# A change to a kernel

A Trainium2 kernel in raw Bass. Each change is traced through the code before it is run; then its result is given, and at the end why.

## The inputs

From the reference program:

~~~python
D_MODEL = 1024
BATCH = 1
SEQ = 512
DEPTH = 2
SSM_GROUP = 16
N_GROUPS = D_MODEL // SSM_GROUP
SSM_STATE = 64
DT_MIN = 1e-3
DT_MAX = 1e-1
N_HEADS = 8
QK_NOPE = 128
QK_ROPE = 64
V_HEAD = 128
Q_LORA = 384
KV_LORA = 256
ROPE_THETA = 10000.0
Q_BLOCK = 128
SM_SCALE = (QK_NOPE + QK_ROPE) ** -0.5
NEG_INF = -1e30
D_FF = 4 * D_MODEL
N_A_LAYERS = DEPTH // 2
N_B_LAYERS = DEPTH - N_A_LAYERS
DN_ALPHA = (2 * DEPTH) ** 0.25
DN_BETA = (8 * DEPTH) ** -0.25
LN_EPS = 1e-5
RMS_EPS = 1e-6
CHUNK = 64
N_KV_HEADS = 2
HEAD_DIM = 64
ATTN_WIDTH = N_HEADS * HEAD_DIM
ROPE_DIM = HEAD_DIM // 4
ROPE_THETA_2 = 500000.0
N_IDX_HEADS = 4
IDX_DIM = 64
TOPK_MAX = 256
SGU_CHUNK = 128
SGU_GROUPS = 8
SGU_WIDTH = D_MODEL - ATTN_WIDTH
SGU_GROUP_DIM = SGU_WIDTH // SGU_GROUPS
D_FF_2 = -(-(8 * D_MODEL) // (3 * 256)) * 256
PLE_DIM = 256
ALPHA = (2 * DEPTH) ** 0.25
BETA = (8 * DEPTH) ** -0.25
Q_COLS = N_HEADS * HEAD_DIM
KV_COLS = N_KV_HEADS * HEAD_DIM
IK_COLS = IDX_DIM
def setup_inputs(seed=0):
    out = dict(first_inputs(seed))
    for name, value in second_inputs(seed + 1).items():
        if name != "x":
            out[name + "_2"] = value
    return out
def setup_inputs(seed=0):
    import zlib
    import numpy as np
    out = dict(_drawn_inputs(seed))
    spreads = {}
    factors = {'ssm_lam_re': 64.0,
     'ssm_lam_im': 39.944,
     'ssm_log_dt': 40.568,
     'ssm_b_re': 53.68,
     'ssm_b_im': 54.608,
     'ssm_c_re': 54.0,
     'ssm_c_im': 54.256,
     'kv_norm_g': 8.0,
     'q_norm_g': 8.0,
     'sgu_b_2': 22.421,
     'sgu_ln_g_2': 90.073,
     'sgu_ln_b_2': 92.844}
    for name, (base, spread) in spreads.items():
        noise = np.random.default_rng([zlib.crc32(name.encode()), seed]).standard_normal(out[name].shape)
        drawn = base * np.exp(spread * noise) if base else spread * noise
        out[name] = __import__('jax').numpy.asarray(drawn.astype(out[name].dtype))
    for name, factor in factors.items():
        out[name] = (out[name] * factor).astype(out[name].dtype)
    return out
~~~

## The kernel

This version passes the check below. Parts that the changes do not touch are left out, as marked.

~~~python
import math
from contextlib import ExitStack
import concourse.bass as bass
from concourse import mybir
F32 = mybir.dt.float32
F32R = mybir.dt.float32r
I32 = mybir.dt.int32
BF16 = mybir.dt.bfloat16
ALU = mybir.AluOpType
ACT = mybir.ActivationFunctionType
AX = mybir.AxisListType
P = 128
D = 1024
S = 512
TT = S // P
KD = D // P
# ... lines 17 to 24 left out
NC = S // L
Q = G // 2
NH, NOPE, ROPE, VH, QL, KVL = 8, 128, 64, 128, 384, 256
# ... lines 28 to 34 stand in the diff
SB = (0, 1, 6, 7)
CAP = 2048
NEG = -1.0e30
# ... lines 38 to 43 left out
def stages_of(w):
# ... lines 45 to 47 left out
    def add(name, n, cols, parts):
# ... lines 49 to 60 left out
        at = 0
# ... lines 62 to 70 left out
    def relu_mlp(l):
        for half in range(2):
            c0 = half * FF1 // 2
# ... lines 74 to 79 left out
    for c in range(2):
        add("kv_b", 1, 2048, lambda j, c=c: [(k * 1024, rows(w["kv_w_b"], k, 1, 1024 * c, 1024)) for k in range(2)])
    for c in range(4):
        add("q_b", 1, 1152, lambda j, c=c: [(0, rows(w["q_w_b"][0], 0, 2, 384 * c, 384)),
                                            (768, rows(w["q_w_b"][0], 2, 1, 384 * c, 384))])
    for n in range(2):
        token("attn_o", w["attn_w_o"][0], 0, KD, 512 * n, 512)
# ... lines 87 to 93 stand in the diff
        for n in range(2):
            token("ple", w["w_ple_2"][l], 0, 2, 512 * n, 512)
# ... lines 96 to 101 left out
def two_blocks(nc, w, out, last=99):
# ... lines 103 to 105 left out
    with ExitStack() as ctx:
        sems = {}
        def sem(name):
            if name not in sems:
                sems[name] = ctx.enter_context(nc.semaphore(name))
            return sems[name]
        base = -(-nc.sbuf_base // 32) * 32
        KB = 1024
        def at(name, kb, shape, dt=F32):
            return nc.alloc_sbuf_tensor_at(name, shape, dt, offset=base + int(kb * KB))
# ... lines 116 to 120 left out
        xh = at("xh", 64, [P, KD, S], F32R)
        xl = at("xl", 80, [P, KD, S], F32R)
        lnp = at("lnp", 96, [P, 2, D])
        rt = at("rt", 104, [P, 1024])
        ft = at("ft", 108, [P, 1024])
        ident = at("ident", 112, [P, 240])
# ... lines 127 to 131 left out
        cos1 = at("cos1", 115.5, [P, TT, 32])
        sin1 = at("sin1", 116, [P, TT, 32])
        cos2 = at("cos2", 116.5, [P, TT, 8])
        sin2 = at("sin2", 116.625, [P, TT, 8])
# ... lines 136 to 147 left out
        bsT = at("bsT", 119.9375, [P, SGG])
        ustep = at("ustep", 120, [P, P])
        nmr = at("nmr", 120.5, [P, TT])
        AR = 120.75
# ... lines 152 to 179 left out
        ckv = at("ckv", AR, [P, TT, KVL + ROPE])
        cq = at("cq", AR + 5, [P, TT, QL])
        krd = at("krd", AR + 11, [P, TT, 2 * ROPE])
# ... lines 183 to 195 left out
        qT = at("qT", AR, [P, 4, S])
        kT = at("kT", AR + 8, [P, 2, S])
        qiT = at("qiT", AR + 12, [P, 2, S])
        kiT = at("kiT", AR + 16, [P, S])
        kvq = at("kvq", AR + 18, [P, TT, 512])
        qtok = at("qtok", AR + 26, [P, TT, 512])
        gu = at("gu", AR + 34, [P, TT, 512])
        vs = at("vs", AR + 42, [P, TT, 512])
        kiw = at("kiw", AR + 50, [P, TT, 68])
        kid = at("kid", AR + 52, [P, TT, 128])
        kdd = at("kdd", AR + 54, [P, TT, 256])
        mask = at("mask", AR + 58, [P, TT, S], BF16)
# ... lines 208 to 214 stand in the diff
        bsn = at("bsn", AR + 84, [SGG, P])
        pin = at("pin", AR + 64, [P, TT, PLE])
        pTh = at("pTh", AR + 68, [P, 2, S], F32R)
        pTl = at("pTl", AR + 72, [P, 2, S], F32R)
        plt = at("plt", AR + 76, [P, TT, 512])
        ps = ctx.enter_context(nc.psum_tensor("ps", [P, 8, 512], F32))
# ... lines 221 to 229 left out
        b_free = [sem(f"b_free{t}") for t in range(TT)]
# ... lines 231 to 243 left out
                body(j, None)
        def xf(c):
# ... lines 246 to 251 stand in the diff
            for i, nm in enumerate(("ssm_lam_re", "ssm_lam_im")):
                sp.dma_start(lam[:, i, :].rearrange("q (a p) -> q a p", a=2),
                             w[nm][0].rearrange("(q a) p -> q a p", a=2)).then_inc(sem("lam_in"), 16)
            sp.dma_start(ldt[:], w["ssm_log_dt"][0].rearrange("(q a) -> q a", a=2)).then_inc(sem("lam_in"), 16)
            for i, nm in enumerate(("ssm_c_re", "ssm_c_im")):
# ... lines 257 to 264 left out
            def load(g0, parts, cols, j, i):
# ... lines 266 to 270 left out
                for c0, src in parts(idx):
                    k, m = src.shape[1], src.shape[2]
                    dst = raw[:, s, c0:c0 + k * m].rearrange("p (k n) -> p k n", k=k)
                    sp.dma_start(dst, src).then_inc(landed[s], 16)
# ... lines 275 to 282 left out
        def _(pool):
            seq = sem("pool_seq")
            n = [0]
            def link(ins):
                n[0] += 1
                ins.then_inc(seq, 1)
                pool.wait_ge(seq, n[0])
            def load(dst, src, name, slow=False):
                pool.dma_start(dst, src, allow_slow_non_contiguous=slow).then_inc(sem(name), 16)
# ... lines 292 to 337 left out
            def scale_res(k):
                pool.wait_ge(sem("lnp_in"), 32 * (k + 1))
                pool.wait_ge(sem("xt_pe"), KD * (k + 1))
                for t in range(TT):
                    link(pool.tensor_tensor(res[:, t, :], res[:, t, :], lnp[:, 0, :], ALU.mult))
                    pool.tensor_tensor(res[:, t, :], res[:, t, :], lnp[:, 1, :], ALU.add).then_inc(sem("res_ok"), 1)
# ... lines 344 to 347 left out
            for l in range(2):
                k = 4 + 2 * l
                pool.wait_ge(sem("xt_lo"), KD * k)
                load(sgp[:, 0, :], w["sgu_ln_g_2"][l].partition_broadcast(P), "sgu_in")
# ... lines 352 to 363 stand in the diff
                scale_res(k)
                ln_params(k + 1)
# ... lines 366 to 368 left out
        def _(pe):
# ... lines 370 to 374 left out
            def channel_major(n, k_tiles, ah, al, first, ready=None):
                g0, a0 = st["g"], st["a"]
                def body(j, i):
                    s, pair = (g0 + j) % 2, (a0 + j) % 2
                    pe.wait_ge(lo_ready, val(g0 + j + 1, i, 2))
                    if a0 + j >= 2:
                        pe.wait_ge(dve_f, val(a0 + j - 1, i, 2))
                    for o in range(2):
                        for k in range(k_tiles):
                            if ready is not None and j == 0 and i is None and o == 0:
                                pe.wait_ge(sem("xt_lo"), ready + k + 1)
                            c = (o * k_tiles + k) * P
                            ins = mm3(ps[:, 2 * pair + o, :], whi[:, s, c:c + P], wlo[:, s, c:c + P],
                                      ah[:, k, :], al[:, k, :], k == 0, k == k_tiles - 1)
                    ins.then_inc(chunk_used, 1)
# ... lines 390 to 401 stand in the diff
                    for t in range(TT):
                        if k == 0 and st["b"] > 0:
                            pe.wait_ge(b_free[t], st["b"])
                        for q in range(m):
                            ins = mm3(ps[:, 4 + t, 0:width], ah[:, k0 + k + q, t * P:(t + 1) * P],
                                      al[:, k0 + k + q, t * P:(t + 1) * P],
                                      whi[:, s, q * width:(q + 1) * width], wlo[:, s, q * width:(q + 1) * width],
                                      k + q == 0, k + q == k_tiles - 1)
                        if k + m == k_tiles and t < TT - 1:
                            ins.then_inc(b_done, 1)
                    ins.then_inc(chunk_used, 1)
                    st["g"] += 1
                    k += m
                st["b"] += 1
            def to_channels(k):
                for t in range(TT):
                    pe.wait_ge(sem("ln_z"), TT * k + t + 1)
                    for c in range(KD // 2 if t < TT - 1 else KD):
                        for u in ([t] if c < KD // 2 else range(TT)):
# ... lines 421 to 430 stand in the diff
            pe.wait_ge(sem("lam_in"), 48)
            pe.wait_ge(sem("c_in"), 64)
            pe.wait_ge(sem("pool_const"), 1)
            pe.wait_ge(sem("ldt_wide"), 1)
            for i in range(3):
                ins = pe.transpose(ps[:, 0, i * Q:(i + 1) * Q], lam[:, i, :], ident[0:Q, 0:Q])
# ... lines 437 to 617 left out
            pe.wait_ge(sem("mla_o_lo"), NH)
            for n in range(2):
                token_major(KD, 512, xh, xl)
            to_channels(2)
            relu_mlp(3)
            to_channels(3)
# ... lines 624 to 637 stand in the diff
                        if t >= 2:
                            pe.wait_ge(sem("lg_rd"), 4 * (3 * l + t - 2) + h + 1)
# ... lines 640 to 662 stand in the diff
                        pe.wait_ge(sem("mask_ok"), TT * l + t + 1)
                    pe.matmul(o, qT[r:r + HD, h // 2, t * P:(t + 1) * P], kT[r:r + HD, h // 4, 0:(t + 1) * P],
                              start=True, stop=False)
                    return pe.matmul(o, identb[:], mask[:, t, 0:(t + 1) * P], start=False, stop=True)
                attention(nm, dsa_score, lambda h, b: kvq[:, b, 128 + (h // 4) * HD:128 + (h // 4 + 1) * HD],
# ... lines 668 to 673 left out
                pe.wait_ge(sem("xt_lo"), KD * (kx + 1))
                turn(f"pt{l}", [lambda t, c=c: pin[:, t, c * P:(c + 1) * P] for c in range(2)])
                pe.wait_ge(sem(f"pt{l}_rd"), 2)
# ... lines 677 to 687 left out
        def _(act):
            st = {"g": 0, "a": 0, "b": 0, "s": 0}
            seq = sem("act_seq")
            def link(ins):
                st["s"] += 1
                ins.then_inc(seq, 1)
                act.wait_ge(seq, st["s"])
            def split(g, i=None):
                if g >= n_chunks:
                    return
                s, n = g % 2, chunk_cols[g]
                act.wait_ge(landed[s], val(32 * (g // 2 + 1), i, 32))
                if g >= 2:
                    act.wait_ge(chunk_used, val(g - 1, i, 2))
                act.activation(whi[:, s, 0:n], raw[:, s, 0:n], ACT.Copy).then_inc(hi_ready, 1)
            def channel_major(n, kind, first):
                g0, a0 = st["g"], st["a"]
                tail = 0 if all(c == chunk_cols[g0] for c in chunk_cols[g0:g0 + n + 2]) else 2
                def body(j, i):
                    pair = (a0 + j) % 2
                    a = a0 + j
                    act.wait_ge(chunk_used, val(g0 + j + 1, i, 2))
                    if a >= 1:
                        act.wait_ge(dve_f, val(a, i, 2))
                    if kind == "relu2":
                        act.activation(rt[:], ps[:, 2 * pair:2 * pair + 2, :].rearrange("p b n -> p (b n)"),
                                       ACT.Relu).then_inc(act_r, 1)
                    elif kind == "glu":
                        act.activation(rt[:, 0:S], ps[:, 2 * pair + 1, :], ACT.Sigmoid).then_inc(act_r, 1)
                    else:
                        act.activation(rt[:, 0:S], ps[:, 2 * pair, :], ACT.Silu).then_inc(act_r, 1)
# ... lines 719 to 721 left out
                    if kind == "relu2":
                        o = hidh[:, 2 * j:2 * j + 2, :] if i is None else hidh[:, bass.ds(i * 4 + 2 * j, 2), :]
                        act.activation(o, ft[:].rearrange("p (b n) -> p b n", b=2), ACT.Copy).then_inc(act_h, 1)
                    else:
                        o = hidh[:, j:j + 1, :] if i is None else hidh[:, bass.ds(i * 2 + j, 1), :]
                        act.activation(o, ft[:, 0:S].rearrange("p (b n) -> p b n", b=1), ACT.Copy).then_inc(act_h, 1)
# ... lines 728 to 737 stand in the diff
                        if evac:
                            for t in range(TT):
                                if t < TT - 1:
                                    act.wait_ge(b_done, 3 * st["b"] + t + 1)
                                else:
                                    act.wait_ge(chunk_used, st["g"])
                                evac(t, ps[:, 4 + t, 0:width])
                        st["b"] += 1
                    if not (hold and k == k_tiles):
                        split(st["g"] + 1)
# ... lines 748 to 756 left out
            def norm(k, last=False):
                row_norms(res, TT * k, sem("ln_var"), sem("ln_sd"), sem("ln_rs"), sem("ln_z"))
                for c in range(KD if not last else 0):
                    act.wait_ge(sem("xt_f"), KD * k + c + 1)
                    act.activation(xh[:, c, :], xf(c), ACT.Copy).then_inc(sem("xt_hi"), 1)
# ... lines 762 to 767 left out
            for n in range(8):
                act.activation(xg[:, 8 * n:8 * n + 8, :].rearrange("p g (j c) -> p g j c", j=L),
                               xc[:, :, n * P:(n + 1) * P].rearrange("p j (g c) -> p g j c", g=8),
                               ACT.Copy).then_inc(sem("xg_ok"), 1)
# ... lines 772 to 777 left out
            for n in range(8):
                act.wait_ge(sem("u_pe"), n + 1)
                act.activation(uu[:, 8 * n:8 * n + 8, :], ps[:, 5 + n % 3, :].rearrange("p (g c) -> p g c", g=8),
                               ACT.Copy).then_inc(sem("u_rd"), 1)
            def mt_copy(m):
                act.wait_ge(sem("mt_pe"), m + 1)
                n = m % 8
                act.activation(mt[m // 8][:, 4 * n:4 * n + 4, :], ps[:, MB[m % 4], :].rearrange("p (q c) -> p q c", q=4),
                               ACT.Copy).then_inc(sem("mt_rd0"), 1)
            for m in range(0, 16, 2):
                mt_copy(m)
            for m in range(0, 8, 2):
                act.wait_ge(sem("s_pe"), m + 1)
                n = m % 4
                act.activation(sst[:, m // 4, 8 * n:8 * n + 8, :], ps[:, 5 + m % 2, :].rearrange("p (q c) -> p q c", q=8),
                               ACT.Copy).then_inc(sem("s_rd0"), 1)
# ... lines 794 to 801 left out
                 ang[:, 0, 128:160], ang[:, 1, 128:160]).then_inc(sem("trig_ok"), 1)
# ... lines 803 to 828 left out
            def keep(dst):
                def evac(t, src):
                    act.activation(dst(t), src, ACT.Copy).then_inc(b_free[t], 1)
                return evac
            token_major(KD, KVL + ROPE, keep(lambda t: ckv[:, t, :]))
            token_major(KD, QL, keep(lambda t: cq[:, t, :]))
            for t in range(TT):
                act.wait_ge(b_free[t], st["b"])
# ... lines 837 to 842 left out
            for n, (dst, g) in enumerate([(ckvh[:, c, :], kvg[:, c:c + 1]) for c in range(2)]
                                         + [(cqh[:, c, :], qg[:, c:c + 1]) for c in range(3)]):
                act.wait_ge(sem("lat_pe"), n + 1)
                act.activation(dst, ps[:, n % 4, :], ACT.Identity, scale=g).then_inc(sem("lat_hi"), 1)
            for c in range(2):
                st["g"] += 1
                act.wait_ge(sem("kn_pe"), c + 1)
                act.activation(kn[:, 4 * c:4 * c + 4, :], ps[:, 0:4, :], ACT.Copy).then_inc(sem("kn_rd"), 1)
                split(st["g"] + 1)
            for c in range(4):
                st["g"] += 1
                act.wait_ge(chunk_used, st["g"])
                act.activation(qrt[:, :, c * P:(c + 1) * P], ps[:, 4 + c % 2, :].rearrange("p (t n) -> p t n", t=TT),
                               ACT.Copy).then_inc(sem("qr_rd"), 1)
                split(st["g"] + 1)
            for n in range(4):
                act.wait_ge(sem("qrt_pe"), n + 1)
                act.activation(qrT[:, n, :], ps[:, n % 4, :], ACT.Copy, scale=SM_SCALE).then_inc(sem("qrt_rd"), 1)
            def attention(name, pt, per, dst):
# ... lines 862 to 869 left out
                def high(n0):
                    act.wait_ge(sem(name + "_o"), (n0 + 1) * per)
                    act.activation(xh[:, dst + n0, :], ps[:, 4 + n0 % 2, :], ACT.Copy).then_inc(sem(name + "_o_hi"), 1)
                exps(0)
                exps(1)
                for u in range(NH * TT):
# ... lines 876 to 881 left out
                    act.activation(pt[h % 2][:, 0:t + 1, t * P:(t + 1) * P],
                                   ps[:, 2 + u % 2, 0:(t + 1) * P].rearrange("p (b n) -> p b n", n=P),
                                   ACT.Copy).then_inc(sem(name + "_pt"), 1)
                    if t == 2 and h >= per and h % per == 0:
                        high(h // per - 1)
                high(NH // per - 1)
            attention("mla", pt1 + [pn1], 1, 0)
            token_major(KD, 512)
            token_major(KD, 512, hold=True)
            norm(2)
# ... lines 892 to 925 stand in the diff
                norm(kx)
                for n in range(2):
                    act.wait_ge(sem(f"pt{l}_pe"), n + 1)
                    act.activation(pTh[:, n, :], ps[:, n, :], ACT.Copy).then_inc(sem(f"pt{l}_hi"), 1)
                for n in range(2):
                    def ple_evac(t, src, n=n):
                        if n == 1:
                            act.wait_ge(sem("pg_ok"), 8 * l + t + 1)
                        act.activation(plt[:, t, :], src, ACT.Copy).then_inc(b_free[t], 1)
                    def gate_evac(t, src, n=n):
# ... lines 936 to 938 left out
                        act.activation((rt, ft)[t % 2][:, 0:512], src, ACT.Sigmoid).then_inc(sem("pg_sig"), 1)
# ... lines 940 to 948 left out
        def _(dve):
            st = {"g": 0, "a": 0, "b": 0, "s": 0}
            seq = sem("dve_seq")
            def link(ins):
                st["s"] += 1
                ins.then_inc(seq, 1)
                dve.wait_ge(seq, st["s"])
            def split(g, i=None):
                if g >= n_chunks:
                    return
                s, n = g % 2, chunk_cols[g]
                dve.wait_ge(hi_ready, val(g + 1, i, 2))
                dve.tensor_tensor(wlo[:, s, 0:n], raw[:, s, 0:n], f32(whi[:, s, 0:n]), ALU.subtract).then_inc(lo_ready, 1)
            def channel_major(n, kind, first):
                g0, a0 = st["g"], st["a"]
                tail = 0 if all(c == chunk_cols[g0] for c in chunk_cols[g0:g0 + n + 2]) else 2
                def body(j, i):
# ... lines 966 to 971 left out
                    if kind == "relu2":
                        dve.tensor_tensor(ft[:], rt[:], rt[:], ALU.mult).then_inc(dve_f, 1)
                    elif kind == "glu":
                        dve.tensor_tensor(ft[:, 0:S], rt[:, 0:S], ps[:, 2 * pair, :], ALU.mult).then_inc(dve_f, 1)
                    else:
                        dve.tensor_tensor(ft[:, 0:S], rt[:, 0:S], ps[:, 2 * pair + 1, :], ALU.mult).then_inc(dve_f, 1)
# ... lines 978 to 989 left out
            def token_major(k_tiles, width, evac=None, hold=False):
                k = 0
                while k < k_tiles:
                    m = min(4 if width > 256 else 8, k_tiles - k)
                    k += m
                    st["g"] += 1
                    if k == k_tiles:
                        if evac:
                            for t in range(TT):
                                if t < TT - 1:
                                    dve.wait_ge(b_done, 3 * st["b"] + t + 1)
                                else:
                                    dve.wait_ge(chunk_used, st["g"])
                                evac(t, ps[:, 4 + t, 0:width])
                        st["b"] += 1
                    if not (hold and k == k_tiles):
                        split(st["g"] + 1)
# ... lines 1007 to 1015 left out
            def add_to_res(n, alpha, half=None, k=0, res_n=0):
                def evac(t, src):
# ... lines 1018 to 1197 left out
            for c in range(KD):
                dve.wait_ge(sem("yt_hi"), c + 1)
                dve.tensor_tensor(xl[:, c, :].rearrange("p (n j) -> p n j", j=L),
                                  ps[:, c % 4, :].rearrange("p (j n) -> p n j", j=L),
                                  f32(xh[:, c, :]).rearrange("p (n j) -> p n j", j=L), ALU.subtract).then_inc(sem("yt_lo"), 1)
# ... lines 1203 to 1211 left out
            def out_proj(k):
                token_major(KD, 512, add_to_res(0, ALPHA, 0, k, k))
                token_major(KD, 512, add_to_res(1, ALPHA, 1, k, k), hold=True)
                norm(k)
            channel_major(KD, "glu", 2)
            dve.wait_ge(sem("res_in"), 16 * TT)
            out_proj(0)
# ... lines 1219 to 1239 stand in the diff
                dve.wait_ge(sem("lat_hi"), n + 1)
                dve.scalar_tensor_tensor(out=lo, in0=ps[:, n % 4, :], scalar=g, in1=f32(hi), op0=ALU.mult,
                                         op1=ALU.subtract).then_inc(sem("lat_rd"), 1)
# ... lines 1243 to 1250 left out
            for c in range(4):
# ... lines 1252 to 1255 left out
                split(st["g"] + 1)
            dve.wait_ge(sem("qr_rd"), 4)
# ... lines 1258 to 1265 stand in the diff
                def first(u):
                    n = (u % TT + 1) * P
# ... lines 1268 to 1287 left out
                low(NH // per - 1)
            attention("mla", pt1 + [pn1], 1, 0)
            out_proj(2)
# ... lines 1291 to 1348 stand in the diff
                    x = scr[:, t - 1, 0:n]
                    link(dve.tensor_tensor(x[:, n - P:n], x[:, n - P:n], chunkm[:], ALU.add))
# ... lines 1351 to 1356 stand in the diff
                out_proj(kx)
                for n in range(2):
                    dve.wait_ge(sem(f"pt{l}_hi"), n + 1)
                    dve.tensor_tensor(pTl[:, n, :], ps[:, n, :], f32(pTh[:, n, :]), ALU.subtract).then_inc(sem(f"pt{l}_rd"), 1)
                for n in range(2):
                    def gate_evac(t, src, n=n):
# ... lines 1363 to 1365 left out
                        dve.tensor_tensor(x, x, plt[:, t, :], ALU.mult).then_inc(b_free[t], 1)
                        dve.wait_ge(b_free[t], st["b"] + 1)
                        r = res[:, t, 512 * n:512 * n + 512]
                        dve.wait_ge(sem("res_ok"), TT * kx + t + 1)
# ... lines 1370 to 1372 left out
                    token_major(KD, 512, gate_evac)
                for half in range(2):
                    channel_major(11, "swiglu", 0)
                    for n in range(2):
                        token_major(11, 512, add_to_res(n, 1.0, n if half == 1 else None, kx + 1),
                                    hold=half == 1 and n == 1)
# ... lines 1379 to 1384 stand in the diff
        'positions_2', 'w_in_2', 'w_o_2', 'ln1_g_2', 'ln1_b_2', 'ln2_g_2', 'ln2_b_2', 'sgu_w_2', 'sgu_b_2',
        'sgu_ln_g_2', 'sgu_ln_b_2', 'w_ffn_in_2', 'w_ffn_out_2', 'w_ple_2', 'w_ple_gate_2']
# ... lines 1387 to 1401 left out
~~~

## The check

Each version is built for the chip and then run in the instruction-level simulator with its race detector on. The run must end, and the outputs must be finite and agree with the reference within bounds. A version can fail by a data race, a semaphore race, a deadlock, NaN or inf, wrong values, a read of memory that it has not written, or a refusal by the build. The simulator fills memory that was never written with NaN and refuses most reads of bytes that still belong to an earlier tile.

## Change 1, to the kernel above

~~~diff
--- before.py
+++ after.py
@@ -28,7 +28,7 @@
 SM_SCALE = (NOPE + ROPE) ** -0.5
 THETA1, THETA2 = 10000.0, 500000.0
 HD, NI, TOPK, ROT = 64, 4, 128, 16
-IN2 = 2116
+IN2_GROUPS = ((512, 512), (1024, 68), (1604, 512), (1092, 512), (0, 512))
 SGW, SGG, PLE = 512, 8, 256
 MB = (3, 4, 7, 0)
 SB_J = 8
@@ -87,7 +87,7 @@
     relu_mlp(1)
     for l in range(2):
         wi = w["w_in_2"][l]
-        for c0, nc in ((0, 512), (512, 512), (1024, 68), (1092, 512), (1604, 512)):
+        for c0, nc in IN2_GROUPS:
             token("w_in", wi, 0, KD, c0, nc)
         for n in range(2):
             token("w_o", w["w_o_2"][l], 0, KD, 512 * n, 512)
@@ -208,7 +208,9 @@
         scr = at("scr", AR + 66, [P, 3, S])
         pn2 = at("pn2", AR + 66, [P, 3, S])
         pt2 = [at("pt2a", AR + 26, [P, TT, S]), at("pt2b", AR + 76, [P, TT, S])]
-        rl = at("rl", AR + 76, [P, NI, S])
+        rl = [at("rl_a", AR + 76, [P, NI, S]), at("rl_b", AR + 26, [P, NI, S])]
+        rot_i = at("rot_i", AR + 62, [P, 4, TT * 4 * 8])
+        rot_q = at("rot_q", AR + 72, [P, 4, TT * 8 * 8])
         wsn = at("wsn", 104, [P, SGG, P])
         wsT = at("wsT", 108, [P, SGG, P])
         sgp = at("sgp", 96, [P, 2, SGW])
@@ -246,6 +248,19 @@
             return (rt, ft)[c // 2 % 2][:, S * (c % 2):S * (c % 2 + 1)]
         def f32(x):
             return x.bitcast(F32)
+        def rope(eng, link, x1, x2, cs, sn, o1, o2, t):
+            eng.tensor_tensor(t[0], x1, cs, ALU.mult)
+            eng.tensor_tensor(t[1], x2, sn, ALU.mult)
+            eng.tensor_tensor(t[2], x1, sn, ALU.mult)
+            link(eng.tensor_tensor(t[3], x2, cs, ALU.mult))
+            eng.tensor_tensor(o1, t[0], t[1], ALU.subtract)
+            return eng.tensor_tensor(o2, t[2], t[3], ALU.add)
+        def rope_heads(eng, link, x, n, room):
+            r = ROT // 2
+            v = x.rearrange("p t (h d) -> p t h d", d=HD)
+            cs, sn = (y[:].unsqueeze(2).broadcast_to([P, TT, n, r]) for y in (cos2, sin2))
+            t = [room[:, i, 0:TT * n * r].rearrange("p (t h k) -> p t h k", t=TT, h=n) for i in range(4)]
+            return rope(eng, link, v[:, :, :, 0:r], v[:, :, :, r:2 * r], cs, sn, v[:, :, :, 0:r], v[:, :, :, r:2 * r], t)
         block = ctx.enter_context(nc.Block())
         @block.sync
         def _(sp):
@@ -352,12 +367,25 @@
                 load(sgp[:, 1, :], w["sgu_ln_b_2"][l].partition_broadcast(P), "sgu_in")
                 load(wsn[:], w["sgu_w_2"][l].rearrange("g t s -> t g s"), "sgu_in")
                 load(bsn[:], w["sgu_b_2"][l], "sgu_in")
+                for t in range(TT):
+                    pool.wait_ge(b_free[t], GROUPS_1 + GROUPS_2 * l + 1)
+                pool.wait_ge(sem("trig_ok"), 1)
+                link(rope_heads(pool, link, kvq[:, :, 0:128], 2, rot_q))
+                for r in range(2):
+                    link(pool.tensor_copy(kdd[:].rearrange("p t (g r d) -> p t g r d", g=2, r=2)[:, :, :, r],
+                                          kvq[:, :, 0:128].rearrange("p t (g d) -> p t g d", g=2)))
                 pool.wait_ge(sem("sgu_in"), 64 * (l + 1))
                 for t in range(TT):
                     pool.wait_ge(sem("vs_z"), 4 * l + t + 1)
                     link(pool.tensor_tensor(vs[:, t, :], vs[:, t, :], sgp[:, 0, :], ALU.mult))
                     pool.tensor_tensor(vs[:, t, :], vs[:, t, :], sgp[:, 1, :], ALU.add).then_inc(sem("vs_ok"), 1)
                 pool.wait_ge(sem("vs_ok"), 4 * (l + 1))
+                pool.wait_ge(sem("ws_rd"), l + 1)
+                pool.tensor_tensor(wsT[:], wsT[:], ustep[:].unsqueeze(1).broadcast_to([P, SGG, P]), ALU.mult)\
+                    .then_inc(sem("ws_ok"), 1)
+                for t in range(TT):
+                    pool.wait_ge(b_free[t], GROUPS_1 + GROUPS_2 * l + 5)
+                rope_heads(pool, link, qtok[:], NH, rot_q).then_inc(sem("q_rot"), 1)
                 ln_params(k)
                 pool.wait_ge(sem("xt_pe"), KD * k + 1)
                 load(pin[:], w["p_2"][l, 0].rearrange("(t p) c -> p t c", p=P), "p_in")
@@ -390,12 +418,14 @@
                 pairs(pe, n, first, 0, body)
                 st["g"] += n
                 st["a"] += n
-            def token_major(k_tiles, width, ah, al, ready=None):
+            def token_major(k_tiles, width, ah, al, ready=None, between=None):
                 k0 = 0
                 k = 0
                 while k < k_tiles:
                     s = st["g"] % 2
                     m = min(4 if width > 256 else 8, k_tiles - k)
+                    if between and k + m == k_tiles:
+                        between()
                     pe.wait_ge(lo_ready, st["g"] + 1)
                     if ready is not None and k == 0:
                         pe.wait_ge(sem("xt_lo"), ready + KD)
@@ -421,10 +451,10 @@
                             ins = pe.transpose(ps[:, c, u * P:(u + 1) * P], res[:, u, c * P:(c + 1) * P], ident[:, 0:P])
                         if t == TT - 1:
                             ins.then_inc(sem("xt_pe"), 1)
-            def turn(name, parts):
+            def turn(name, parts, rd=None):
                 for n, piece in enumerate(parts):
                     if n >= 4:
-                        pe.wait_ge(sem(name + "_rd"), n - 3)
+                        pe.wait_ge(*(rd[n - 4] if rd else (sem(name + "_rd"), n - 3)))
                     for t in range(TT):
                         ins = pe.transpose(ps[:, n % 4, t * P:(t + 1) * P], piece(t), ident[:, 0:P])
                     ins.then_inc(sem(name + "_pe"), 1)
@@ -624,14 +654,30 @@
             for l in range(2):
                 kx = 4 + 2 * l
                 nm = f"dsa{l}"
-                for n, width in enumerate((512, 512, 68, 512, 512)):
-                    token_major(KD, width, xh, xl, KD * (kx - 1) if n == 0 else None)
-                pe.wait_ge(sem("rope2_ok"), l + 1)
-                turn(f"in{l}", [lambda t, c=c: qtok[:, t, c * P:(c + 1) * P] for c in range(4)]
-                     + [lambda t, c=c: kdd[:, t, c * P:(c + 1) * P] for c in range(2)]
-                     + [lambda t, c=c: kvq[:, t, 256 + c * P:256 + (c + 1) * P] for c in range(2)]
-                     + [lambda t: kid[:, t, :]])
-                pe.wait_ge(sem(f"in{l}_rd"), 9)
+                assert st["b"] == GROUPS_1 + GROUPS_2 * l
+                def turn_index():
+                    pe.wait_ge(sem("i_rot"), l + 1)
+                    turn(f"in{l}", [lambda t, c=c: kvq[:, t, 256 + c * P:256 + (c + 1) * P] for c in range(2)]
+                         + [lambda t: kid[:, t, :]])
+                def turn_sgu():
+                    pe.wait_ge(sem("sgu_in"), 64 * (l + 1))
+                    pe.wait_ge(sem("lg_rd"), 12 * (l + 1))
+                    for g in range(SGG):
+                        ins = pe.transpose(ps[:, g // 4, (g % 4) * P:(g % 4 + 1) * P], wsn[:, g, :], ident[:, 0:P])
+                    ins.then_inc(sem("ws_pe"), 1)
+                    pe.transpose(ps[:, 2, 0:SGG], bsn[:], ident[0:SGG, 0:SGG]).then_inc(sem("ws_pe"), 1)
+                def spatial_gate():
+                    pe.wait_ge(sem("ws_ok"), l + 1)
+                    pe.wait_ge(sem("bs_rd"), l + 1)
+                    pe.wait_ge(sem("vs_ok"), 4 * (l + 1))
+                    for g in range(SGG):
+                        ins = pe.matmul(ps[:, g // 2, (g % 2) * 256:(g % 2 + 1) * 256], wsT[:, g, :],
+                                        vs[:, :, g * 64:(g + 1) * 64], start=True, stop=True)
+                    ins.then_inc(sem("sg_pe"), 1)
+                token_major(KD, 512, xh, xl, KD * (kx - 1))
+                token_major(KD, 68, xh, xl)
+                token_major(KD, 512, xh, xl, between=turn_index)
+                pe.wait_ge(sem(f"in{l}_rd"), 3)
                 for t in range(1, TT):
                     n = (t + 1) * P
                     for h in range(NI):
@@ -640,23 +686,15 @@
                         r = (h % 2) * IXD
                         pe.matmul(ps[:, h, 0:n], qiT[r:r + IXD, h // 2, t * P:(t + 1) * P], kiT[r:r + IXD, 0:n],
                                   start=True, stop=True).then_inc(sem("lg_pe"), 1)
-                pe.wait_ge(sem("sgu_in"), 64 * (l + 1))
-                for t in range(TT):
-                    pe.wait_ge(b_free[t], st["b"])
-                for g in range(SGG):
-                    ins = pe.transpose(ps[:, 4 + g // 4, (g % 4) * P:(g % 4 + 1) * P], wsn[:, g, :], ident[:, 0:P])
-                ins.then_inc(sem("ws_pe"), 1)
-                pe.transpose(ps[:, 6, 0:SGG], bsn[:], ident[0:SGG, 0:SGG]).then_inc(sem("ws_pe"), 1)
-                pe.wait_ge(sem("ws_ok"), l + 1)
-                pe.wait_ge(sem("vs_ok"), 4 * (l + 1))
-                for g in range(SGG):
-                    ins = pe.matmul(ps[:, 4 + g // 2, (g % 2) * 256:(g % 2 + 1) * 256], wsT[:, g, :],
-                                    vs[:, :, g * 64:(g + 1) * 64], start=True, stop=True)
-                ins.then_inc(sem("sg_pe"), 1)
-                pe.wait_ge(sem("lg_rd"), 12 * (l + 1))
+                token_major(KD, 512, xh, xl, between=turn_sgu)
+                token_major(KD, 512, xh, xl, between=spatial_gate)
                 pe.wait_ge(sem("bo_ok"), l + 1)
-                turn(f"bo{l}", [lambda t, c=c: gu[:, t, c * P:(c + 1) * P] for c in range(4)])
-                pe.wait_ge(sem(f"bo{l}_rd"), 4)
+                pe.wait_ge(sem("q_rot"), l + 1)
+                turn(f"bo{l}", [lambda t, c=c: kdd[:, t, c * P:(c + 1) * P] for c in range(2)]
+                     + [lambda t, c=c: gu[:, t, c * P:(c + 1) * P] for c in range(4)]
+                     + [lambda t, c=c: qtok[:, t, c * P:(c + 1) * P] for c in range(4)],
+                     [(sem(f"kt{l}_rd"), c + 1) for c in range(2)] + [(sem(f"bo{l}_rd"), c + 1) for c in range(4)])
+                pe.wait_ge(sem(f"qt{l}_rd"), 4)
                 def dsa_score(h, t, o):
                     r = (h % 2) * HD
                     if h == 0:
@@ -728,10 +766,12 @@
                 pairs(act, n, first, tail, body)
                 st["g"] += n
                 st["a"] += n
-            def token_major(k_tiles, width, evac=None, hold=False):
+            def token_major(k_tiles, width, evac=None, hold=False, between=None):
                 k = 0
                 while k < k_tiles:
                     m = min(4 if width > 256 else 8, k_tiles - k)
+                    if between and k + m == k_tiles:
+                        between()
                     k += m
                     st["g"] += 1
                     if k == k_tiles:
@@ -892,34 +932,39 @@
             relu_mlp(3)
             for l in range(2):
                 kx = 4 + 2 * l
-                token_major(KD, 512, keep(lambda t: qtok[:, t, :]))
                 token_major(KD, 512, keep(lambda t: kvq[:, t, :]))
                 token_major(KD, 68, keep(lambda t: kiw[:, t, :]))
-                def gelu(dst, name):
+                def gelu(dst):
                     def evac(t, src):
                         act.activation(dst[:, t, :], src, ACT.Gelu_apprx_tanh).then_inc(b_free[t], 1)
                     return evac
-                token_major(KD, 512, gelu(gu, "gu"))
-                token_major(KD, 512, gelu(vs, "vs"))
-                for n, dst in enumerate([qT[:, c, :] for c in range(4)] + [kT[:, c, :] for c in range(2)]
-                                        + [qiT[:, c, :] for c in range(2)] + [kiT[:]]):
-                    act.wait_ge(sem(f"in{l}_pe"), n + 1)
-                    act.activation(dst, ps[:, n % 4, :], ACT.Copy, scale=HD ** -0.5 if n < 4 else 1.0)\
-                       .then_inc(sem(f"in{l}_rd"), 1)
+                def index_turned():
+                    for n, dst in enumerate([qiT[:, c, :] for c in range(2)] + [kiT[:]]):
+                        act.wait_ge(sem(f"in{l}_pe"), n + 1)
+                        act.activation(dst, ps[:, n % 4, :], ACT.Copy).then_inc(sem(f"in{l}_rd"), 1)
+                def sgu_turned():
+                    act.wait_ge(sem("ws_pe"), 2 * l + 2)
+                    act.activation(wsT[:], ps[:, 0:2, :].rearrange("p b (g n) -> p (b g) n", n=P), ACT.Copy)\
+                       .then_inc(sem("ws_rd"), 1)
+                    act.activation(bsT[:], ps[:, 2, 0:SGG], ACT.Copy).then_inc(sem("bs_rd"), 1)
+                token_major(KD, 512, gelu(vs), between=index_turned)
                 for t in range(1, TT):
                     for h in range(NI):
                         m = 4 * (3 * l + t - 1) + h
                         act.wait_ge(sem("lg_pe"), m + 1)
-                        if t >= 2:
-                            act.wait_ge(sem("sc_ok"), 4 * (3 * l + t - 2) + h + 1)
-                        act.activation(rl[:, h, 0:(t + 1) * P], ps[:, h, 0:(t + 1) * P], ACT.Relu).then_inc(sem("lg_rd"), 1)
+                        if t >= 3:
+                            act.wait_ge(sem("sc_ok"), 4 * (3 * l + t - 3) + h + 1)
+                        act.activation(rl[t % 2][:, h, 0:(t + 1) * P], ps[:, h, 0:(t + 1) * P], ACT.Relu)\
+                           .then_inc(sem("lg_rd"), 1)
                 row_norms(vs, TT * l, sem("vs_var"), sem("vs_sd"), sem("vs_rs"), sem("vs_z"))
-                act.wait_ge(sem("ws_pe"), 2 * l + 1)
-                act.activation(wsT[:], ps[:, 4:6, :].rearrange("p b (g n) -> p (b g) n", n=P), ACT.Copy)\
-                   .then_inc(sem("ws_rd"), 1)
-                for n in range(4):
+                token_major(KD, 512, gelu(gu), between=sgu_turned)
+                act.wait_ge(sem("sc_ok"), 12 * (l + 1))
+                token_major(KD, 512, keep(lambda t: qtok[:, t, :]))
+                for n, (dst, scale, what) in enumerate([(kT[:, c, :], 1.0, f"kt{l}_rd") for c in range(2)]
+                                                       + [(xh[:, 4 + c, :], 1.0, f"bo{l}_hi") for c in range(4)]
+                                                       + [(qT[:, c, :], HD ** -0.5, f"qt{l}_rd") for c in range(4)]):
                     act.wait_ge(sem(f"bo{l}_pe"), n + 1)
-                    act.activation(xh[:, 4 + n, :], ps[:, n, :], ACT.Copy).then_inc(sem(f"bo{l}_hi"), 1)
+                    act.activation(dst, ps[:, n % 4, :], ACT.Copy, scale=scale).then_inc(sem(what), 1)
                 attention(f"dsa{l}", pt2 + [pn2], 2, 0)
                 token_major(KD, 512)
                 token_major(KD, 512, hold=True)
@@ -1219,21 +1264,14 @@
             relu_mlp(1)
             token_major(KD, KVL + ROPE)
             token_major(KD, QL)
-            def rope(x1, x2, cs, sn, o1, o2, tmp):
-                t = [tmp(i) for i in range(4)]
-                dve.tensor_tensor(t[0], x1, cs, ALU.mult)
-                dve.tensor_tensor(t[1], x2, sn, ALU.mult)
-                dve.tensor_tensor(t[2], x1, sn, ALU.mult)
-                link(dve.tensor_tensor(t[3], x2, cs, ALU.mult))
-                dve.tensor_tensor(o1, t[0], t[1], ALU.subtract)
-                return dve.tensor_tensor(o2, t[2], t[3], ALU.add)
             dve.wait_ge(sem("rms_sd"), 1)
             link(dve.reciprocal(mv[:], bst[:, :, :, 0]))
             for t in range(TT):
                 link(dve.tensor_scalar(ckv[:, t, 0:KVL], ckv[:, t, 0:KVL], mv[:, t, 0:1], None, ALU.mult))
                 link(dve.tensor_scalar(cq[:, t, :], cq[:, t, :], mv[:, t, 1:2], None, ALU.mult))
-            link(rope(ckv[:, :, KVL:KVL + 32], ckv[:, :, KVL + 32:KVL + 64], cos1[:], sin1[:],
-                 krd[:, :, 0:32], krd[:, :, 32:64], lambda i: rt[:, 128 * i:128 * i + 128].rearrange("p (t k) -> p t k", t=TT)))
+            link(rope(dve, link, ckv[:, :, KVL:KVL + 32], ckv[:, :, KVL + 32:KVL + 64], cos1[:], sin1[:],
+                      krd[:, :, 0:32], krd[:, :, 32:64],
+                      [rt[:, 128 * i:128 * i + 128].rearrange("p (t k) -> p t k", t=TT) for i in range(4)]))
             dve.tensor_copy(krd[:, :, 64:128], krd[:, :, 0:64]).then_inc(sem("rms_ok"), 1)
             for n, (lo, hi, g) in enumerate([(ckvl[:, c, :], ckvh[:, c, :], kvg[:, c:c + 1]) for c in range(2)]
                                             + [(cql[:, c, :], cqh[:, c, :], qg[:, c:c + 1]) for c in range(3)]):
@@ -1258,8 +1296,8 @@
             for t in range(TT):
                 v = qrt[:, t, :].rearrange("p (h d) -> p h d", h=NH)
                 cs, sn = (x[:, t:t + 1, :].broadcast_to([P, NH, 32]) for x in (cos1, sin1))
-                rope(v[:, :, 0:32], v[:, :, 32:64], cs, sn, v[:, :, 0:32], v[:, :, 32:64],
-                     lambda i: rt[:, 256 * i:256 * i + 256].rearrange("p (h k) -> p h k", h=NH))\
+                rope(dve, link, v[:, :, 0:32], v[:, :, 32:64], cs, sn, v[:, :, 0:32], v[:, :, 32:64],
+                     [rt[:, 256 * i:256 * i + 256].rearrange("p (h k) -> p h k", h=NH) for i in range(4)])\
                     .then_inc(sem("qrope_ok"), 1)
                 dve.wait_ge(sem("qrope_ok"), t + 1)
             def attention(name, pt, per, dst):
@@ -1291,58 +1329,56 @@
             relu_mlp(3)
             for l in range(2):
                 kx = 4 + 2 * l
-                for width in (512, 512, 68, 512):
-                    token_major(KD, width)
                 token_major(KD, 512)
+                token_major(KD, 68)
                 for t in range(TT):
                     dve.wait_ge(b_free[t], st["b"])
-                for t in range(TT):
-                    def heads(x, n):
-                        return x.rearrange("p (h d) -> p h d", d=HD)
-                    for x, n in ((qtok[:, t, :], 8), (kvq[:, t, 0:128], 2), (kvq[:, t, 256:512], 4), (kiw[:, t, 0:64], 1)):
-                        v = heads(x, n)
-                        cs, sn = (y[:, t:t + 1, :].broadcast_to([P, n, 8]) for y in (cos2, sin2))
-                        link(rope(v[:, :, 0:8], v[:, :, 8:16], cs, sn, v[:, :, 0:8], v[:, :, 8:16],
-                                  lambda i: ft[:, 64 * i:64 * i + 8 * n].rearrange("p (h k) -> p h k", h=n)))
-                for t in range(TT):
-                    v = kvq[:, t, 0:128].rearrange("p (g d) -> p g d", g=2).unsqueeze(2).broadcast_to([P, 2, 2, HD])
-                    link(dve.tensor_copy(kdd[:, t, :].rearrange("p (g r d) -> p g r d", g=2, r=2), v))
+                rope_heads(dve, link, kvq[:, :, 256:512], NI, rot_i).then_inc(sem("i_rot_q"), 1)
+                dve.wait_ge(sem("i_rot_q"), l + 1)
+                link(rope_heads(dve, link, kiw[:, :, 0:64], 1, rot_i))
                 link(dve.tensor_scalar(kiw[:, :, 64:68], kiw[:, :, 64:68], (NI * IXD) ** -0.5, None, ALU.mult))
                 link(dve.tensor_copy(kid[:, :, 0:64], kiw[:, :, 0:64]))
-                dve.tensor_copy(kid[:, :, 64:128], kiw[:, :, 0:64]).then_inc(sem("rope2_ok"), 1)
+                dve.tensor_copy(kid[:, :, 64:128], kiw[:, :, 0:64]).then_inc(sem("i_rot"), 1)
+                token_major(KD, 512)
                 for t in range(1, TT):
                     n = (t + 1) * P
                     for h in range(NI):
                         m = 4 * (3 * l + t - 1) + h
                         dve.wait_ge(sem("lg_rd"), m + 1)
                         wcol = kiw[:, t, 64 + h:65 + h]
+                        x = rl[t % 2][:, h, 0:n]
                         if h == 0:
-                            ins = dve.tensor_scalar(scr[:, t - 1, 0:n], rl[:, h, 0:n], wcol, None, ALU.mult)
+                            ins = dve.tensor_scalar(scr[:, t - 1, 0:n], x, wcol, None, ALU.mult)
                         else:
-                            ins = dve.scalar_tensor_tensor(out=scr[:, t - 1, 0:n], in0=rl[:, h, 0:n], scalar=wcol,
+                            ins = dve.scalar_tensor_tensor(out=scr[:, t - 1, 0:n], in0=x, scalar=wcol,
                                                            in1=scr[:, t - 1, 0:n], op0=ALU.mult, op1=ALU.add)
                         ins.then_inc(sem("sc_ok"), 1)
                         dve.wait_ge(sem("sc_ok"), m + 1)
-                dve.wait_ge(sem("sgu_in"), 64 * (l + 1))
                 for t in range(TT):
+                    dve.wait_ge(b_free[t], st["b"])
                     stats(vs, t, SGW, "vs_var")
                 for t in range(TT):
                     inverse(t, sem("vs_sd"), 4 * l + t + 1, sem("vs_rs"))
-                dve.wait_ge(sem("ws_pe"), 2 * l + 2)
-                link(dve.tensor_copy(bsT[:], ps[:, 6, 0:SGG]))
-                dve.wait_ge(sem("ws_rd"), l + 1)
-                dve.tensor_tensor(wsT[:], wsT[:], ustep[:].unsqueeze(1).broadcast_to([P, SGG, P]), ALU.mult)\
-                   .then_inc(sem("ws_ok"), 1)
-                dve.wait_ge(sem("sg_pe"), l + 1)
-                for g in range(SGG):
-                    v = ps[:, 4 + g // 2, (g % 2) * 256:(g % 2 + 1) * 256].rearrange("p (t c) -> p t c", t=TT)
-                    o = gu[:, :, g * 64:(g + 1) * 64]
-                    ins = dve.scalar_tensor_tensor(out=o, in0=v, scalar=bsT[:, g:g + 1], in1=o, op0=ALU.add, op1=ALU.mult)
-                ins.then_inc(sem("bo_ok"), 1)
-                for n in range(4):
-                    dve.wait_ge(sem(f"bo{l}_hi"), n + 1)
-                    dve.tensor_tensor(xl[:, 4 + n, :], ps[:, n, :], f32(xh[:, 4 + n, :]), ALU.subtract)\
-                       .then_inc(sem(f"bo{l}_rd"), 1)
+                g0 = st["g"]
+                st["g"] += 4
+                st["b"] += 2
+                def gate():
+                    dve.wait_ge(sem("sg_pe"), l + 1)
+                    dve.wait_ge(sem("bs_rd"), l + 1)
+                    for g in range(SGG):
+                        v = ps[:, g // 2, (g % 2) * 256:(g % 2 + 1) * 256].rearrange("p (t c) -> p t c", t=TT)
+                        o = gu[:, :, g * 64:(g + 1) * 64]
+                        ins = dve.scalar_tensor_tensor(out=o, in0=v, scalar=bsT[:, g:g + 1], in1=o, op0=ALU.add,
+                                                       op1=ALU.mult)
+                    ins.then_inc(sem("bo_ok"), 1)
+                def gated_low():
+                    for n in range(4):
+                        dve.wait_ge(sem(f"bo{l}_hi"), n + 1)
+                        dve.tensor_tensor(xl[:, 4 + n, :], ps[:, (n + 2) % 4, :], f32(xh[:, 4 + n, :]), ALU.subtract)\
+                           .then_inc(sem(f"bo{l}_rd"), 1)
+                meanwhile = {(1, 11): lambda: split(g0 + 2), (2, 3): lambda: split(g0 + 3),
+                             (2, 11): lambda: split(g0 + 4), (2, 15): gate, (3, 3): lambda: split(g0 + 5),
+                             (3, 8): gated_low}
                 dve.tensor_copy(mask[:, 0, 0:P], chunkm[:]).then_inc(sem("mask_ok"), 1)
                 for t in range(1, TT):
                     n = (t + 1) * P
@@ -1351,6 +1387,8 @@
                     for r in range(TOPK // 8):
                         link(dve.max(m8[:], x))
                         link(dve.match_replace(x, m8[:], x, TAKEN))
+                        if (t, r) in meanwhile:
+                            meanwhile[t, r]()
                     dve.tensor_scalar(mask[:, t, 0:n], x, TAKEN / 2, NEG, ALU.is_gt, ALU.mult)\
                        .then_inc(sem("mask_ok"), 1)
                 attention(f"dsa{l}", pt2 + [pn2], 2, 0)
@@ -1379,6 +1417,8 @@
                 norm(kx + 1, last=l == 1)
 POOL_CONST = 13
 IXD = 64
+GROUPS_1 = 14
+GROUPS_2 = 15
 _INS = ['x', 'positions', 'ln_mix_g', 'ln_mix_b', 'ln_ffn_g', 'ln_ffn_b', 'w_ff1', 'w_ff2', 'ssm_lam_re',
         'ssm_lam_im', 'ssm_log_dt', 'ssm_b_re', 'ssm_b_im', 'ssm_c_re', 'ssm_c_im', 'ssm_d', 'ssm_w_glu',
         'ssm_w_out', 'kv_w_a', 'kv_norm_g', 'kv_w_b', 'q_w_a', 'q_norm_g', 'q_w_b', 'attn_w_o', 'p_2',
~~~

### Trace

1. The diff in order.
- `IN2_GROUPS` reorders the w_in stream to kvq, kiw, vs, gu, qtok, and `stages_of` uses it.
- Allocation: `rl` becomes two buffers (AR+76, AR+26); `rot_i` is at AR+62, `rot_q` at AR+72.
- `rope` and `rope_heads` become shared helpers, `rope_heads` over [P, TT, n, 8].
- Pool gains the k rotation, the `kdd` copies, the `wsT` mask and the q rotation (`ws_ok`, `q_rot`).
- PE: `between` hooks, `turn(rd=)`, `i_rot`; SGU work moves to banks 0-3.
- ACT: new group order, new evacuations, `bs_rd`, `sc_ok` waits, the ten-piece `bo` turn.
- DVE: batched index rope, split/gate/low work inside the top-k loop; at module level, new group constants.

2. Weight columns. Old pairs were (0,512) q, (512,512) kv, (1024,68), (1092,512) gu, (1604,512) vs. The new tuple is kv, 68, 1604, 1092, 0. ACT evacuates `kvq`, `kiw`, `gelu(vs)`, `gelu(gu)`, `qtok`. These match, and PE issues widths 512, 68, 512, 512, 512. Chunks per group are 2, 1, 2, 2, 2; call them 0..8.

3. Group constants. Before the layer-2 loop: out_proj 2, relu_mlp 4, ckv and cq 2, out_proj 2, relu_mlp 4, so 14. Per layer: w_in 5, w_o 2, ple/gate 4, ffn 4, so 15. Pool's waits +1 and +5 then name the kvq and qtok groups. PE's `assert st["b"] == GROUPS_1 + GROUPS_2 * l` agrees.

4. Addresses in KB from AR.
- `rl_b` is 4*512*4 = 8: 26..34, exactly qtok and pt2a.
- `rl_a` is 76..84, and bsn starts at 84.
- `mask` is 58..62 and `rot_i` 4*128*4 = 2, so 62..64. `pin` begins at 64.
- `scr` is 66..72 and `rot_q` 4*256*4 = 4, so 72..76, exactly pTl.

Does qtok overwrite a live rl_b? ACT does `act.wait_ge(sem("sc_ok"), 12 * (l + 1))` before evacuating qtok, which closes it. Does Pool's rot_q hit pTl of layer 0 in layer 1? Pool waits for `b_free` of layer 1's first group. That group runs after the PE matmuls that read pTl, so it is ordered.

5. Helper shapes. For q, `t` takes TT*8*8 = 256 elements per slot, the size of rot_q; for index heads 4*4*8 = 128, the size of rot_i. The operands have a partition plus three free dims; the Vector-engine scalar page of the Trainium skill names the form as three 3-D patterns. An operand's partitions are carried separately from its step pairs, so three free dims fit. All Pool operands are SBUF.

The first three products are not linked, only `t[3]` is. Does the wait cover t[0..2]? Pool is a strict FIFO, each core handles its own partitions in sequence, and completion needs all eight cores. Every partition is also read by the core that wrote it, so the cross-core stale read in the GPSIMD reference does not arise. In place, `o1` overwrites x1 only after the linked t[3], which follows t[2]'s read.

6. Pool k rotation. It waits for all four `b_free` at +1, then `trig_ok`. DVE rotates `kvq[:, :, 256:512]` while Pool touches 0:128: disjoint bytes. The lines that write cos2 and sin2 are left out; the printed tail before `trig_ok` covers `ang` 128:160, which is TT*8 = 32 columns, fitting those tables. `kdd` copies have shape [P,4,2,64] on both sides, each linked. PE reads kdd after `q_rot`, a later Pool increment.

7. Index turn. DVE after groups 1 and 2 has split chunks up to 4 (last call `split(3+1)`). PE chunk 3 needs `lo_ready` for chunk 3, present. It then calls `turn_index`, waiting for `i_rot`. DVE raises i_rot after `b_free` at +2, before its third token_major, so it does not need chunk 3. ACT's `split(5)` needs chunk_used 4, that is chunk 3, which precedes the hook. `index_turned` then empties banks 0,1,2. Chunk 4 is already split. No cycle here.

8. Logits. PE waits in_rd 3 and uses banks 0-3 by h. Bank 3 was last drained before `xt_lo`, which PE waited on. ACT at t=1 writes rl[1], t=2 rl[0], t=3 rl[1] again. For t=3, h=0 in layer 0 the wait is sc_ok 4*0+0+1 = 1, the count DVE sets for t=1, h=0; for h=3 it is 4. In layer 1 it is 13..16, again t=1's. The reuse is guarded. Layer 1's t=1 write to rl_b follows PE's layer-0 reads of pt2a.

9. SGU turn. PE runs chunk 5 (DVE `split(5)` and `split(6)` done in its third token_major), then `lg_rd` 12*(l+1). Transposes go to banks 0,1 and 2, all drained. ACT waits ws_pe 2l+2, copies wsT and bsT, raising `ws_rd` and `bs_rd`. Pool waits ws_rd before the in-place ustep mask. ustep's writer is left out. Is Pool stuck ahead of ws_rd? It waits vs_z, from ACT's row_norms. ACT runs that before gu's token_major, and it needs only DVE stats after the sc loop. DVE stats wait b_free at +3, the vs group. The chain moves.

10. DVE splits in the top-k loop. g0 = 5, and normal calls would be split(7), (8), (9), (10); the dictionary gives g0+2..g0+5, the same.
- (1,11) split(7): ACT's split(7) needs chunk 5 only.
- (2,3) split(8): ACT's split(8) needs chunk 6, already split, behind turn_sgu.
- (2,11) split(9): ACT needs chunk 7 done, enabled by (1,11). Its load needs slot 1 freed by split(7), also done.
- (2,15) gate: sg_pe comes after chunk 7 and before chunk 8, enabled.
- (3,3) split(10): needs chunk 8, enabled by (2,3) and by spatial_gate's ws_ok, bs_rd and vs_ok, none of which need later DVE work.
- r runs 0..15, so every key is met.

11. Gate data. spatial_gate writes banks 0-3: 0,1 are freed via ws_ok after ws_rd, 2 by bs_rd, 3 by lg_rd. DVE reads `gu` without its own b_free wait. Is that a race with gelu? PE at chunk 7, k == 0, waited all `b_free[t]` for the gu group, then issued the matmul that raises sg_pe. DVE waits sg_pe, so the order passes through PE. DVE reads banks 0-3 while PE and ACT use 4-7: no shared bank. PE's next write to banks 0-3 waits `bo_ok`.

12. The bo turn. Pieces: n=0,1 kdd, 2..5 gu, 6..9 qtok. Waits: n=4 kt_rd 1, n=5 kt_rd 2, n=6 bo_rd 1, n=9 bo_rd 4. Each names the reader of the piece four back. DVE reads bank (n+2)%4 for gu piece n: 2,3,0,1, matching turn positions 2..5. At (3,8) gated_low waits bo_hi 1..4; ACT reaches them after two kt copies. PE's later pieces wait bo_rd, which DVE is giving. PE needs bo_ok (raised at (2,15)) and q_rot (Pool, after qtok's evacuation). There is no cycle.

Does `xh[:, 4+n]` overwrite the w_in operand? The turn follows all group-5 matmuls in PE order, and matmuls complete in program order, so bo_pe covers them. xl follows through bo_hi.

13. Attention. qT, kT are complete by `qt_rd` 4; kt_rd precedes in ACT order. The mask gate stays `mask_ok`. pn2 shares bytes with scr, and the exps lines are left out; the change leaves DVE's order intact, top-k wholly before its `attention`, where `first` runs. pt2a over qtok is safe, since PE has transposed qtok before qt_rd.

Pool's `ln_params` overlays sgp only after vs_ok 4*(l+1), with more waits now in front.

14. Weighing. No unmet semaphore count, overlap of live bytes or shared bank was found. The riskiest new access is DVE's gate reading ACT's gu with no direct wait; PE's `pe.wait_ge(b_free[t], st["b"])` before sg_pe closes it. What remains is left-out lines: the producers of ustep and the trig tables, and any other use of the removed `IN2`. The forecast is that the check passes.

Verdict before the run: it passes the check (chance of passing: 84 in 100).

### Result

The version passed the check.

## Why change 1 passed

A near version failed with a semaphore race:

~~~text
SemaphoreRace: Activation (I-11753) increments semaphore 191:bo0_rd from 6 to 7 and is not ordered after PE (I-6604)'s wait for it >= 4, which can be met by DVE (I-14716) (incremented it to 4) and also by this update: on hardware the wait may pass after either.
~~~

From that version to this one:

~~~diff
--- before.py
+++ after.py
@@ -452,8 +452,8 @@
                         if t == TT - 1:
                             ins.then_inc(sem("xt_pe"), 1)
-            def turn(name, parts):
+            def turn(name, parts, rd=None):
                 for n, piece in enumerate(parts):
                     if n >= 4:
-                        pe.wait_ge(sem(name + "_rd"), n - 3)
+                        pe.wait_ge(*(rd[n - 4] if rd else (sem(name + "_rd"), n - 3)))
                     for t in range(TT):
                         ins = pe.transpose(ps[:, n % 4, t * P:(t + 1) * P], piece(t), ident[:, 0:P])
@@ -693,6 +693,7 @@
                 turn(f"bo{l}", [lambda t, c=c: kdd[:, t, c * P:(c + 1) * P] for c in range(2)]
                      + [lambda t, c=c: gu[:, t, c * P:(c + 1) * P] for c in range(4)]
-                     + [lambda t, c=c: qtok[:, t, c * P:(c + 1) * P] for c in range(4)])
-                pe.wait_ge(sem(f"bo{l}_rd"), 10)
+                     + [lambda t, c=c: qtok[:, t, c * P:(c + 1) * P] for c in range(4)],
+                     [(sem(f"kt{l}_rd"), c + 1) for c in range(2)] + [(sem(f"bo{l}_rd"), c + 1) for c in range(4)])
+                pe.wait_ge(sem(f"qt{l}_rd"), 4)
                 def dsa_score(h, t, o):
                     r = (h % 2) * HD
@@ -960,10 +961,9 @@
                 act.wait_ge(sem("sc_ok"), 12 * (l + 1))
                 token_major(KD, 512, keep(lambda t: qtok[:, t, :]))
-                for n, (dst, scale, high) in enumerate([(kT[:, c, :], 1.0, 0) for c in range(2)]
-                                                       + [(xh[:, 4 + c, :], 1.0, 1) for c in range(4)]
-                                                       + [(qT[:, c, :], HD ** -0.5, 0) for c in range(4)]):
+                for n, (dst, scale, what) in enumerate([(kT[:, c, :], 1.0, f"kt{l}_rd") for c in range(2)]
+                                                       + [(xh[:, 4 + c, :], 1.0, f"bo{l}_hi") for c in range(4)]
+                                                       + [(qT[:, c, :], HD ** -0.5, f"qt{l}_rd") for c in range(4)]):
                     act.wait_ge(sem(f"bo{l}_pe"), n + 1)
-                    act.activation(dst, ps[:, n % 4, :], ACT.Copy, scale=scale)\
-                       .then_inc(sem(f"bo{l}_hi") if high else sem(f"bo{l}_rd"), 1)
+                    act.activation(dst, ps[:, n % 4, :], ACT.Copy, scale=scale).then_inc(sem(what), 1)
                 attention(f"dsa{l}", pt2 + [pn2], 2, 0)
                 token_major(KD, 512)
~~~

The ten-piece `bo` turn is the place most easily broken. ACT empties pieces 0, 1 and 6 to 9, while DVE finishes with pieces 2 to 5. PE may reuse a bank only when the reader of the piece four back has finished.

The list `[(sem(f"kt{l}_rd"), c + 1) for c in range(2)] + [(sem(f"bo{l}_rd"), c + 1) for c in range(4)]` names that reader. `kt{l}_rd` and `qt{l}_rd` rise only from ACT, and `bo{l}_rd` only from DVE. `pe.wait_ge(sem(f"qt{l}_rd"), 4)` closes the turn.

In the near version ACT's kT and qT copies and DVE's subtracts all raised `bo{l}_rd`, up to 10. PE's wait for 4 stood before piece 7, which reuses bank 3 from piece 3. The message names DVE's increment to 4 and ACT's 6 to 7, the first qT copy. Piece 6 needed only a count of 3, so ACT could copy it and supply the fourth increment before DVE had read piece 3.

The message applies the rule: a wait must not be open to an increment that is ordered neither after the wait nor after the increments that the wait counted. PE could then overwrite bank 3 early, so the code shows a real hazard there. A chip was not run.

The trace in hindsight. The forecast was right. Step 12 decided it: it paired n=4, 5 with `kt{l}_rd` and n=6 to 9 with `bo{l}_rd`, and matched banks 2, 3, 0, 1. It did not say that each of these semaphores has one incrementing engine, which is the point the near version broke; step 14 ranked the `gu` read as riskiest instead. The recounts hold: groups 14 and 15, chunks 2, 1, 2, 2, 2, splits 7 to 10, and `sc_ok` 13 to 16 for layer 1.

Step 3 rested partly on the left-out body of `relu_mlp`, and steps 6, 9 and 13 on left-out lines. The pass settles the doubt about `IN2`, and the doubts about `ustep` and the trig tables for the simulator only.

To carry over. When one bank-reuse loop is extended to pieces drained by two engines, list which engine raises the semaphore at each wait, and check that no unordered increment from the other engine can supply the same count.
